# A change to a kernel

A Trainium2 kernel in raw Bass. Each change is traced through the code before it is run; then its result is given, and at the end why.

## The inputs

From the reference program:

~~~python
D_MODEL = 1024
BATCH = 1
SEQ = 256
DEPTH = 2
N_MIXERS = 2
SSM_EXPAND = 2
SSM_D_INNER = SSM_EXPAND * D_MODEL
SSM_HEADDIM = 64
SSM_N_HEADS = SSM_D_INNER // SSM_HEADDIM
SSM_N_GROUPS = 8
SSM_HEADS_PER_GROUP = SSM_N_HEADS // SSM_N_GROUPS
SSM_D_STATE = 128
SSM_CONV_K = 4
SSM_CHUNK = 128
SSM_CONV_DIM = SSM_D_INNER + 2 * SSM_N_GROUPS * SSM_D_STATE
SSM_IN_DIM = SSM_D_INNER + SSM_CONV_DIM + SSM_N_HEADS
ATTN_HEAD_DIM = 64
ATTN_N_HEADS = D_MODEL // (2 * ATTN_HEAD_DIM)
ATTN_V_DIM = 2 * ATTN_HEAD_DIM
ATTN_QKV_DIM = 3 * D_MODEL
ROT_DIM = ATTN_HEAD_DIM // 4
ROPE_THETA = 500000.0
Q_BLOCK = 128
MOE_GROUPS = 4
MOE_EXPERTS_PER_GROUP = 8
MOE_N_EXPERTS = MOE_GROUPS * MOE_EXPERTS_PER_GROUP
MOE_TOP_K = 2
MOE_D_FF = 512
MOE_BLOCK = 128
DEEPNORM_ALPHA = (2 * DEPTH) ** 0.25
DEEPNORM_BETA = (8 * DEPTH) ** -0.25
NORM_EPS = 1e-5
N_SSM_LAYERS = (DEPTH + N_MIXERS - 1) // N_MIXERS
N_ATTN_LAYERS = DEPTH // N_MIXERS
N_META = 16
EXPAND = 2
BLOCK = 128
def setup_inputs(seed=0):
    out = dict(first_inputs(seed))
    for name, value in second_inputs(seed + 1).items():
        if name != "x":
            out[name + "_2"] = value
    return out
def setup_inputs(seed=0):
    import zlib
    import numpy as np
    out = dict(_drawn_inputs(seed))
    spreads = {}
    factors = {'ssm_d': 5.437,
     'ssm_norm_w': 3.256,
     'attn_lam_k2': 3.53,
     'attn_subln_w': 5.825,
     'norm_g_2': 6.636,
     'mla_g_q_lat_2': 8.0,
     'mla_g_kv_lat_2': 8.0,
     'mla_g_qn_2': 8.0,
     'mla_g_kn_2': 8.0,
     'swa_g_qn_2': 8.0,
     'swa_g_kn_2': 8.0,
     'swa_sink_2': 8.0,
     'lru_b_a_2': 64.0,
     'lru_b_x_2': 63.924,
     'lru_conv_b_2': 8.0}
    for name, (base, spread) in spreads.items():
        noise = np.random.default_rng([zlib.crc32(name.encode()), seed]).standard_normal(out[name].shape)
        drawn = base * np.exp(spread * noise) if base else spread * noise
        out[name] = jnp.asarray(drawn.astype(out[name].dtype))
    for name, factor in factors.items():
        out[name] = (out[name] * factor).astype(out[name].dtype)
    return out
~~~

## The kernel

This version passes the check below. Parts that the changes do not touch are left out, as marked.

~~~python
import itertools
import math
from contextlib import ExitStack
import numpy as np
import concourse.bass as bass
from concourse import mybir
ALU = mybir.AluOpType
ACT = mybir.ActivationFunctionType
AXX = mybir.AxisListType.X
F32 = mybir.dt.float32
BF16 = mybir.dt.bfloat16
I32 = mybir.dt.int32
U32 = mybir.dt.uint32
U16 = mybir.dt.uint16
NSLOT = 7
CAP = 64
NE = 32
ALPHA = 4.0 ** 0.25
EPS1 = 1e-5
EPS2 = 1e-6
# ... lines 21 to 39 left out
    def __init__(self, sem, keys, after=None):
        self.sem, self.keys, self.raised, self.after = sem, list(keys), 0, after
# ... lines 42 to 46 left out
    def up(self, *key):
        assert self.keys[self.raised] == key, (self.keys[self.raised], key)
        assert not self.after or self.after.raised == len(self.after.keys)
        self.raised += 1
        return self.sem, 1
# ... lines 52 to 56 left out
    def up(self):
        self.n += 1
        return self.sem, 1
# ... lines 60 to 65 left out
        before, self.gone[id(b)], self.at[key] = self.gone.get(id(b)), gone, b
# ... lines 67 to 83 left out
def area(t, at, shape):
    n = int(np.prod(shape))
    ap = t[:, at:at + n]
    if len(shape) == 2:
        ap = ap.rearrange("p (a b) -> p a b", a=shape[0])
    elif len(shape) == 3:
        ap = ap.rearrange("p (a b c) -> p a b c", a=shape[0], b=shape[1])
    elif len(shape) == 4:
        ap = ap.rearrange("p (a b c d) -> p a b c d", a=shape[0], b=shape[1], c=shape[2])
    return ap
# ... lines 94 to 102 left out
def build(nc, A, out):
    ctx = ExitStack()
    with ctx:
        def sb(name, shape, dt=F32):
            return ctx.enter_context(nc.sbuf_tensor(name, shape, dt))
        def sem(name):
            return ctx.enter_context(nc.semaphore(name))
        def sig(name, *ranges):
            return Sig(sem(name), each(*ranges))
        def then(before, *ranges):
            return Sig(before.sem, each(*ranges), before)
        ps = [ctx.enter_context(nc.psum_tensor(f"ps{i}", [128, 512], F32)) for i in range(8)]
        ring_t = sb("ring", [128, NSLOT, 4096])
        acum_rows = nc.dram_tensor("acum_rows", (32, 256), F32, kind="Internal").ap()
        cF = sb("cF", [128, 3, 128])
        ident, triu, triS = cF[:, 0, :], cF[:, 1, :], cF[:, 2, :]
        cB = sb("cB", [128, 8, 128], BF16)
        identb, negU, mask = cB[:, 0, :], cB[:, 1:5, :], cB[:, 1, :]
        swm = sb("swm", [128, 3, 272], BF16)
        ones = sb("ones", [128, 128])
        halves = sb("halves", [128, 8])
        flags = sb("flags", [128, 2])
        col = sb("col", [128, NCOL])
# ... lines 126 to 137 stand in the diff
        def C(name, i=0, n=1):
            b = COLS[name][0]
            return col[:, b + i:b + i + n]
# ... lines 141 to 146 stand in the diff
            return w[r0:r1, c0:c1].rearrange("(k p) n -> p k n", p=128)
        def project(e, bout, lhs, rhs, ks, start=True, stop=True):
            ks = list(ks)
            for k in ks:
                i = e.matmul(bout, lhs(k), rhs(k), start=start and k == ks[0], stop=stop and k == ks[-1])
            return i
# ... lines 153 to 159 stand in the diff
        turned = Sig(sem("turned"), [(s, t, n) for s in ("x0", "m0", "f0", "m1") for t in range(2) for n in range(2)])
        xT_in = Sig(sem("xT_in"), [k for k in turned.keys if k[0] != "x0" or k[2] == 0])
# ... lines 162 to 168 left out
        dtA_in, acum_mm, dte_d, expa_e = (sig(n, range(1)) for n in ("dtA_in", "acum_mm", "dte_d", "expa_e"))
# ... lines 170 to 173 left out
        rows_out, rows_in = sem("rows_out"), [sem("rows_in0"), sem("rows_in1")]
        dec_e, dec_in = sig("dec_e", G8, range(2)), sig("dec_in", G8)
        mm_S, S0_in = sig("mm_S", G8), sig("S0_in", G8)
        mm_y, mm_off, yv_in, off_in = sig("mm_y", G8), sig("mm_off", G8), sig("yv_in", G8), sig("off_in", G8)
# ... lines 178 to 185 left out
        gat_mm, xg0, xg1 = sig("gat_mm", L2, P16, range(2)), sig("xg0", L2, P16), sig("xg1", L2, P16)
# ... lines 187 to 205 left out
        sl_var, sl_rs, sl_in = sig("sl_var", range(2)), sig("sl_rs", range(2)), sig("sl_in", range(2))
        oT_mm, oT_in = sig("oT_mm", range(2), range(2)), sig("oT_in", range(2), range(2))
        ao_mm = sig("ao_mm", range(2), range(2), range(2))
        spl_abs, spl_ln = then(dt_abs, range(1)), then(dt_ln, range(1))
        ZR = [(0, 2), (0, 0), (0, 1), (1, 2), (1, 0), (1, 1)]
        z_sq, z_var, z_rs = Sig(y_sq.sem, ZR, y_sq), Sig(y_var.sem, ZR, y_var), Sig(sem("z_rs"), ZR)
        mz_in, mzT_in = then(ygT_in, range(1)), then(cs_in, range(1))
        mx_in = then(mzT_in, range(1))
        z_in = Sig(y_norm.sem, ZR[1:], y_norm)
        z_mm = Sig(tr_y.sem, [k + (n,) for k in ZR for n in range(2 if k[0] or k[1] < 2 else 1)], tr_y)
# ... lines 216 to 222 stand in the diff
        eg_mm, eg_in = then(mm_S, range(16)), then(expa_e, range(16))
        PQ = [(u, t) for u in U8 for t in range(2 if 0 < u < 4 else 3)]
        pq_mm, pk_mm = Sig(mm_y.sem, PQ, mm_y), Sig(mm_off.sem, [k for k in PQ if k[0] < 5], mm_off)
        pq_in = Sig(sem("pq_in"), [(u, t) for u in U8 for t in range(2 if u else 3)])
        pk_in = Sig(sem("pk_in"), [k for k in pq_in.keys if k[0] < 5])
        pq_m, pk_m, kp_u = then(dte_d, range(4, 8)), then(e_sub, (4,)), sig("kp_u", range(4))
# ... lines 229 to 233 left out
        es_exp = then(nega_e, U8, range(2), range(3))
# ... lines 235 to 246 left out
        oo_in = then(yv_in, range(2), range(2))
        og_in, lr_in, lt_in = then(zs_in, G8, range(2)), then(mx_in, G8, G8), then(Bl_in, G8)
        la_in, rt_in, ix_in = then(dec_e, G8), then(S0_in, G8), then(y_rs, G8)
        class Ring:
            def __init__(self):
                self.sems = [sem(f"slot{i}") for i in range(NSLOT)] + [rows_in[0]]
                self.arrived, self.gone, self.chunks = [0] * NSLOT + [16 * 3], [None] * (NSLOT + 1), {}
                self.order = list(range(NSLOT + 1))
            def add(self, key, pieces, gone, slots=NSLOT):
                s = next(x for x in self.order if x < slots)
                self.last(s)
                self.arrived[s] += 16 * pieces
                self.chunks[key] = (s, self.arrived[s], self.gone[s])
                self.gone[s] = gone
            def last(self, s):
                self.order.remove(s)
# ... lines 263 to 269 stand in the diff
            def before(self, *key):
                return self.chunks[key][2]
        ring = Ring()
# ... lines 273 to 276 left out
            if g % 2 == 0:
                ring.add(("BC", g // 2), 1, mm_conv(g + 1, 1))
# ... lines 279 to 292 stand in the diff
        ring.add(("ao", 0), 1, ao_mm(0, 1, 1), NSLOT - 1)
        ring.add(("ao", 1), 1, ao_mm(1, 1, 1), NSLOT - 1)
        ring.gone[NSLOT - 1] = sc_mm(7, 1)
        for x in (NSLOT - 1, ring.chunks["ao", 0][0], ring.chunks["ao", 1][0]):
            ring.last(x)
        ring_moe(1)
        E = NSLOT - 2
# ... lines 300 to 331 left out
        zs, cv, cs = m(2, 2, 256), m(4, 256), m(2, 4, 256)
        xdt, xD, yv = m(2, 256), m(2, 256), m(2, 256)
        dec = m(2, 4, 128)
        segr, acT = lnb, zs[0:32, 0, 0, :]
        xde, Bl, S0 = m(256), m(128), m(256)
        m = Arena(small, 704)
# ... lines 338 to 344 left out
        S, SW, SWT = m(2, 2, 128), m(2, 2, 128), m(2, 2, 128)
        Sb = m(512).bitcast(BF16).rearrange("p (i t n) -> p i t n", i=2, t=2)
# ... lines 347 to 353 stand in the diff
        pf, lp, lam = m(2), m(2), m(4)
# ... lines 355 to 360 left out
        oT = area(big, 0, (8, 256))
        qT = [area(big, 2048, (4, 256)), area(big, 3072, (4, 256))]
        kT = [area(ring_t[:, NSLOT - 1, :], i * 1024, (4, 256)) for i in range(2)]
        m = Arena(small, 704)
        m(32)
        zss, zrs = m(3, 2), m(4)
# ... lines 367 to 369 left out
        zt = [area(work, 4608 + t * 1024, (1024,)) for t in range(3)]
# ... lines 371 to 396 left out
        gate_b, up_b, th_b, row_b = ps[0], ps[1], ps[1], ps[2:4]
# ... lines 398 to 401 left out
        ab, eb, ob = Banks(ps), Banks(ps), Banks(ps)
        def tensor_warm(e, bank, n):
            for i in range(n):
                e.matmul(bank[:, :], identb, negU.rearrange("p a b -> p (a b)"), start=True, stop=True)
# ... lines 406 to 433 left out
        def tensor_scan(e, g, part):
# ... lines 435 to 466 left out
            elif part == 2:
# ... lines 468 to 474 left out
                e.matmul(ps[6][:, 0:256], CT[:, 128:256], S0, start=True, stop=True).then_inc(*mm_off.up(g))
# ... lines 476 to 496 left out
        def tensor_router(e, l, bank, turn, idle):
            s = f"m{l}"
            if l == 0:
# ... lines 500 to 509 stand in the diff
                                   lambda k: wrt[:, l, k, :], range(4 * n, 4 * n + 4), start=n == 0, stop=n == 1)
                last.then_inc(*lg_mm.up(l, t))
        def tensor_ranks(e, l, bank, counts, idle):
            e.wait_ge(*chosen(l, 0))
            e.matmul(bank[:, 0:32], triS, mk[:, 0, :], start=True, stop=True)
            e.matmul(bank[:, 32:64], ones[:, :], mk[:, 0, :], start=True, stop=False)
            e.matmul(counts[:, 0:32], ones[:, :], mk[:, 0, :], start=True, stop=False)
            tensor_warm(e, idle, 10)
            e.wait_ge(*chosen(l, 1))
            e.matmul(bank[:, 32:64], triS, mk[:, 1, :], start=False, stop=True).then_inc(*rank_mm.up(l))
            e.matmul(counts[:, 0:32], ones[:, :], mk[:, 1, :], start=False, stop=True).then_inc(*cnt_mm.up(l))
            tensor_warm(e, idle, 6)
        def tensor_gather(e, l, s):
# ... lines 523 to 527 left out
            for i in range(2):
# ... lines 529 to 544 left out
                last.then_inc(*gat_mm.up(l, s, i))
# ... lines 546 to 552 left out
        def tensor_hidden(e, l, p):
# ... lines 554 to 558 left out
            for name, b, done in (("mg", gate_b, gate_mm), ("mu", up_b, up_mm)):
# ... lines 560 to 563 left out
                for a in range(2):
# ... lines 565 to 572 left out
                    last.then_inc(*done.up(l, p, a))
# ... lines 574 to 605 left out
        def tensor_moe(e, l):
            tensor_gather(e, l, 0)
            tensor_turn_w(e, l, 0)
            for p in P16:
                tensor_hidden(e, l, p)
                if 0 < p < NE // 2 - 1:
# ... lines 612 to 615 left out
                if p + 2 < NE // 2:
                    tensor_gather(e, l, 1 if p == 0 else p + 2)
                if p + 1 < NE // 2:
                    tensor_turn_w(e, l, p + 1)
                tensor_down(e, l, p)
# ... lines 621 to 633 stand in the diff
        X_DVE = [(t, what) for t in range(2) for what in ("x", "h", "hT", "r0", "r1")] + [(2, "shift"), (2, "back")]
        X_ACT = [(t,) for t in range(2)]
        def flag(l):
            return flags[:, l:l + 1][0:1, 0:1].bitcast(I32)
        def crowded(e, l, body, own, keys, go, v=None):
            v = e.value_load(flag(l)) if v is None else v
            paired = body is sync_crowded
            with e.If(v):
                with e.Fori(0, NE // 2 if paired else NE) as i:
# ... lines 643 to 682 left out
        def vector_crowded(e, l, i, x):
            xp, xd, xa = Sig(x_pe, X_PE), Sig(x_dve, X_DVE), Sig(x_act, X_ACT)
            for t in range(2):
# ... lines 686 to 692 left out
                for n in range(2):
                    hh = h[:, t, n * 512:(n + 1) * 512]
                    e.wait_ge(*xp(t, f"d{n}"))
                    e.tensor_tensor(hh, hh, ps[3 + n][:, :], ALU.add).then_inc(*xd.up(t, f"r{n}"))
# ... lines 697 to 699 left out
        def sync_crowded(e, l, i, x):
# ... lines 701 to 703 left out
            e.dma_start(xl[:, 0:3072], xT_rows).then_inc(x_dma, 16)
# ... lines 705 to 729 left out
        def tensor_scores(e, hd):
            hg, hh = hd // 4, hd % 4
# ... lines 732 to 751 left out
        def tensor_values(e, hd):
            hg, hh = hd // 4, hd % 4
# ... lines 754 to 787 left out
        def tensor_attention(e):
            for t in range(2):
# ... lines 790 to 794 left out
                if t == 0:
                    e.wait_ge(*xT_in("f0", 0, 1))
# ... lines 797 to 1128 left out
        def tensor_odd_first(e, name, c0, c1):
            e.wait_ge(*ring("ow", 0))
            wv = kview(8, 512)(ring.view("ow", 0))
            done, gone_in, skip = (oc_mm, oc_in, 0) if name == "oc" else (og_mm, og_in, 16)
# ... lines 1133 to 1152 left out
        def tensor_odd_gate(e, cb):
            wv = kview(8, 512)(ring.view("ow", cb))
            for j in range(2):
# ... lines 1156 to 1158 left out
                project(e, b[:, 0:256], lambda k: wv[:, k, 256 + j * 128:256 + (j + 1) * 128],
                        lambda k: xT[:, k, 16:272], range(8)).then_inc(*og_mm.up(cb, j))
# ... lines 1161 to 1203 left out
        def tensor(e):
            e.wait_ge(*zeroed("ones"))
# ... lines 1206 to 1214 left out
            e.wait_ge(*xT_in("x0", 1, 0))
# ... lines 1216 to 1225 left out
            e.wait_ge(*dtA_in(0))
# ... lines 1227 to 1262 left out
        def scalar_turned(e, s, t, n, bank):
            e.wait_ge(*turned(s, t, n))
            e.copy(xT[:, 4 * n:4 * n + 4, t * 128:(t + 1) * 128],
                   bank[:, :].rearrange("p (k t) -> p k t", k=4)).then_inc(*xT_in.up(s, t, n))
        def scalar_load_ln(e, i):
            e.dma_start(lnb[:, :, :], A["lnp"][i:i + 1, :, :].broadcast_to([128, 2, 1024])).then_inc(ln_in, 16)
        def scalar_cs(e, g):
            e.wait_ge(*conv(g, 1))
            if g > 1:
                e.wait_ge(*mm_off(g - 2))
            e.activation(cs[:, g % 2], cv, ACT.Silu).then_inc(*cs_in.up(g))
# ... lines 1274 to 1281 left out
        def scalar_mamba(e):
# ... lines 1283 to 1287 left out
            e.activation(t1, t1, ACT.Exp, scale=-1.0).then_inc(*as_.up())
            e.wait_ge(*as_())
            e.activation(t2, t1, ACT.Ln, bias=1.0).then_inc(*dt_ln.up(0))
            e.wait_ge(*acT_in(0))
            e.dma_start(acum_rows, acT).then_inc(rows_out, 16)
            e.wait_ge(*dte_d(0))
            e.activation(dte, dte, ACT.Exp).then_inc(*as_.up())
            e.activation(expa, acum, ACT.Exp).then_inc(*expa_e.up(0))
            scalar_cs(e, 0)
            e.wait_ge(rows_out, 16)
# ... lines 1298 to 1300 left out
            for g in range(8):
# ... lines 1302 to 1310 left out
                elif g == 7:
# ... lines 1312 to 1315 left out
                e.activation(xD[:, 0], yv[:, 0], ACT.Square, accum_out=ssq[:, 0:1]).then_inc(*as_.up())
                e.activation(xD[:, 1], yv[:, 1], ACT.Square, accum_out=ssq[:, 1:2]).then_inc(*y_sq.up(g))
                if g < 7:
                    scalar_cs(e, g + 1)
                    scalar_z(e, g + 1)
                e.wait_ge(*tr_y(g))
# ... lines 1322 to 1331 stand in the diff
            e.activation(s4[:, :, 4], s4[:, :, 3], ACT.Exp).then_inc(*e_exp.up(l))
        def gathered(s, i):
# ... lines 1334 to 1337 left out
        def scalar_gathered(e, l, s):
            e.wait_ge(*gat_mm(l, s, 1))
            e.copy(gathered(s, 1), row_b[1][:, :].rearrange("p (k n) -> p k n", k=4 if s < 2 else 2)
                   ).then_inc(*xg1.up(l, s))
        def scalar_turned_w(e, l, p):
            e.wait_ge(*swt_mm(l, p))
            if p > 1:
# ... lines 1345 to 1353 stand in the diff
            e.wait_ge(*rest_in(l))
            e.copy(hb[:, 1], rest).then_inc(*hb2_in.up(l))
            for p in P16:
                e.wait_ge(*gate_mm(l, p, 1))
# ... lines 1358 to 1365 stand in the diff
                if p:
                    e.wait_ge(*dn_mm(l, p - 1, 1))
                e.copy(hT, th_b[:, :].rearrange("p (f s) -> p f s", f=4)).then_inc(*hT_in.up(l, p))
                if p + 2 < NE // 2:
                    scalar_gathered(e, l, 1 if p == 0 else p + 2)
                if p + 1 < NE // 2:
                    scalar_turned_w(e, l, p + 1)
                e.wait_ge(*dn_mm(l, p, 1))
# ... lines 1374 to 1391 stand in the diff
            e.wait_ge(*qkv_mm(hg, w, t))
# ... lines 1393 to 1399 left out
        def scalar_scores(e, hd):
            i = hd % 2
            e.wait_ge(*sc_max(hd))
            for c in range(2):
                b = ab["sc", hd, c]
                e.activation(ae[i][:, c, 0:128], b[:, 0:128], ACT.Exp, bias=mxs[i][:, c, 0:1], scale=64 ** -0.5,
                             accum_out=sums[i][:, c, 0:1]).then_inc(*as_.up())
                e.activation(ae[i][:, c, 128:384], b[:, 128:384], ACT.Exp, bias=mxs[i][:, c, 1:2], scale=64 ** -0.5,
                             accum_out=sums[i][:, c, 1:2]).then_inc(*sc_exp.up(hd, c))
# ... lines 1409 to 1411 left out
        def scalar_values(e, hd):
            b = ab["av", hd]
            e.wait_ge(*av_mm(hd))
            e.copy(osb[:, hd % 4], b[:, 0:256].rearrange("p (t e) -> p t e", t=2)).then_inc(*as_.up())
            e.wait_ge(*as_())
            e.activation(b[:, 0:128], b[:, 0:128], ACT.Square, accum_out=ss[:, hd % 4, 0:1]).then_inc(*as_.up())
            e.activation(b[:, 128:256], b[:, 128:256], ACT.Square, accum_out=ss[:, hd % 4, 1:2]).then_inc(*av_in.up(hd))
        def scalar_subln(e, hg):
            for hp in range(2):
                e.wait_ge(*oT_mm(hg, hp))
                at = 4 * hg + 2 * hp
                e.activation(oT[:, at:at + 2, :], ab["oT", hg, hp][:, :].rearrange("p (h t) -> p h t", h=2),
                             ACT.Copy, scale=C("subln")).then_inc(*oT_in.up(hg, hp))
        def scalar_attention(e):
# ... lines 1426 to 1471 left out
            scalar_values(e, 7)
# ... lines 1473 to 1479 stand in the diff
            e.activation(yT[:, n, :], eb["eg", n][:, 0:272], ACT.Silu).then_inc(*eg_in.up(n))
# ... lines 1481 to 1490 left out
        def scalar_proj_kv(e, u):
            for t in range(2 if u else 3):
# ... lines 1493 to 1495 left out
                e.copy(UK[:, t, :, 0:128], kv4[:, :, 0:128] if u < 4 else two(b, 0)).then_inc(*as_.up())
                e.copy(VM if t == 2 else vb[u % 2][:, t, :, :], kv4[:, :, 128:256] if u < 4 else two(b, 256)).then_inc(*pk_in.up(u, t))
        def scalar_norm(e, i, u):
# ... lines 1499 to 1509 left out
            e.activation(squares[i][:, 0:T, :, 0:D], (UQ, UK)[i][:, 0:T, :, 0:D], ACT.Square).then_inc(*nr_sq.up(i, u))
        def scalar_turned_unit(e, i, u):
            N, RR, M = ((QN, QR, QM), (KN, KR, KM))[i]
            n = 256 if 0 < u < 4 else 272
            for j in range(3 if u < 4 else 2):
                e.wait_ge(*tu_mm(i, u, j))
                b, to = eb["tu", i, u, j], N[u % 2][:, j, :] if j < 2 else RR[u % 2]
                if u == 0:
                    e.copy(M[:, j, :, :], b[:, 256:384].rearrange("p (u t) -> p u t", u=4)[:, :, 0:16]).then_inc(*as_.up())
                if i and j == 1 and 0 < u < 4:
                    e.wait_ge(*tu_in(1, 0, 2))
                    e.copy(N[u % 2][:, :, 256:272], M[:, 0:2, u, :]).then_inc(*as_.up())
                if i and j == 2 and 0 < u:
                    e.copy(RR[u % 2][:, 256:272], M[:, 2, u, :]).then_inc(*as_.up())
                e.copy(to[:, 0:n], b[:, 0:n]).then_inc(*tu_in.up(i, u, j))
        def scalar_even_scores(e, u, j):
            e.wait_ge(*es_max(u, j))
            for t in range(3):
                r, b = (mrows(j), eb["es", u, 0, 2]) if t == 2 else (slice(0, 128), eb["es", u, j, t])
                e.activation(es[j][r, t, :], b[r, 0:272], ACT.Exp, bias=mxn[j][r, t:t + 1],
                             scale=128 ** -0.5 if u >= 4 else 192 ** -0.5,
                             accum_out=sm[j][r, t:t + 1]).then_inc(*es_exp.up(u, j, t))
# ... lines 1532 to 1538 left out
        def scalar_latent_sums(e, t):
            for s, (a0, n) in enumerate(((0, 384), (384, 256))):
                e.wait_ge(*as_())
                i = e.activation(junk[:, 0:n], lat[:, t, a0:a0 + n], ACT.Square, scale=n ** -0.5,
                                 accum_out=s2[0][:, t, s:s + 1])
                i.then_inc(*(l_sq.up(t) if s else as_.up()))
        def scalar_latent(e, s):
            n, gname, dT = ((384, "gq", cqT), (256, "gkv", ckT))[s]
            for j in range(n // 128):
                e.wait_ge(*lT_mm(s, j))
                e.activation(dT[:, j, 0:272], eb["lT", s, j][:, 0:272], ACT.Copy, scale=C(gname, j)).then_inc(*lT_in.up(s, j))
        def scalar_even(e):
            e.copy(xT[:, :, 256:272], mzT[:, :, :]).then_inc(*mx_in.up(0))
# ... lines 1552 to 1557 stand in the diff
            for t in range(2):
                for c, (a0, cols) in enumerate(((0, 512), (512, 192))):
# ... lines 1560 to 1606 left out
            e.activation(spl, spl, ACT.Exp, scale=-1.0).then_inc(*as_.up())
            e.wait_ge(*as_())
# ... lines 1609 to 1622 left out
        def scalar_odd(e):
            scalar_odd_gate(e, 0)
            for cb in range(8):
# ... lines 1626 to 1628 left out
                for x, (ki, j, r) in enumerate(each(range(2), range(2), range(2))):
                    e.wait_ge(*lr_mm(cb, x))
                    e.activation((rr, ii)[ki][i][:, j, r, 16 * r:272], eb["lr", cb, x][:, 16 * r:272], ACT.Sigmoid,
                                 bias=C(("ba", "bx")[ki], 16 * r + 2 * cb + j)).then_inc(*lr_in.up(cb, x))
# ... lines 1633 to 1635 left out
                for dst, scale, done in ((tt[i], spl, lt_in), (aa[i], sp3, la_in)):
                    for j, r in each(range(2), range(2)):
                        at = 16 * r + 2 * cb + j
                        a = e.activation(dst[:, j, r, 16 * r:272], rr[i][:, j, r, 16 * r:272], ACT.Tanh if done is lt_in else ACT.Exp,
                                         scale=scale[:, at:at + 1])
                        a.then_inc(*(done.up(cb) if j and r else as_.up()))
# ... lines 1642 to 1651 left out
        def scalar(e):
            e.dma_start(cF[:, :, :], A["cF"]).then_inc(ident_in, 16)
            e.dma_start(col[:, :], A["col"]).then_inc(consts, 16)
            e.dma_start(row[:, :], A["row"].broadcast_to([128, NROW])).then_inc(consts, 16)
            e.dma_start(cB[:, :, :].bitcast(U16), A["cB"]).then_inc(consts, 16)
# ... lines 1657 to 1664 left out
        def vector_conv(e, g, half):
# ... lines 1666 to 1668 left out
            for j in range(2):
# ... lines 1670 to 1672 left out
                e.tensor_scalar(o, b, C("conv_w", 4 * blk + 3), C("conv_b", blk), ALU.mult, ALU.add).then_inc(*vs.up())
# ... lines 1674 to 1678 left out
        def vector_mamba(e):
# ... lines 1680 to 1696 left out
            e.tensor_tensor(dtA, dt, bc(nega, 1, 2), ALU.mult).then_inc(*dtA_in.up(0))
# ... lines 1698 to 1706 left out
            for g in range(8):
                i, hs_ = g % 2, slice(4 * g, 4 * g + 4)
                x4 = ps[0][:, :].rearrange("p (t h q) -> p t h q", t=2, h=4)
                if g:
                    e.wait_ge(rows_in[g % 2], 16 * ((g + 1) // 2))
                    e.wait_ge(*mm_y(g - 1))
                    for t in range(2):
                        for hh in range(4):
# ... lines 1715 to 1717 left out
                            a.then_inc(*(dec_d.up(g, t) if hh == 3 else vs.up()))
# ... lines 1719 to 1747 left out
                e.wait_ge(*mm_off(g))
# ... lines 1749 to 1763 left out
        def vector_residual(e, acc, t, done, last=None):
            for n in range(2):
                hh = h[:, t, n * 512:(n + 1) * 512]
                e.wait_ge(*done(t, n))
                i = e.scalar_tensor_tensor(out=hh, in0=hh, scalar=ALPHA, in1=acc[t][n][:, :], op0=ALU.mult, op1=ALU.add)
                i.then_inc(*(last if last and t and n else vs.up()))
        def vector_ln(e, s, t, acc=None, done=None):
            for n in range(2):
                hh = h[:, t, n * 512:(n + 1) * 512]
                if acc:
                    e.wait_ge(*done(t, n))
# ... lines 1775 to 1777 left out
                e.bn_stats(st[:, t, n, :], hh).then_inc(*vs.up())
# ... lines 1779 to 1851 left out
        def vector_lists(e, l, s):
            iota64 = R("iota")[:, 0:64]
            if s > 4:
                e.wait_ge(*gat_mm(l, s - 3, 1))
# ... lines 1856 to 1868 left out
        def vector_gathered(e, l, s):
            e.wait_ge(*gat_mm(l, s, 0))
            e.tensor_copy(gathered(s, 0), row_b[0][:, :].rearrange("p (k n) -> p k n", k=4 if s < 2 else 2)
                          ).then_inc(*xg0.up(l, s))
        def vector_moe(e, l):
# ... lines 1874 to 1900 left out
            for p in P16:
# ... lines 1902 to 1908 left out
                if p + 2 < NE // 2:
                    vector_gathered(e, l, 1 if p == 0 else p + 2)
                    vector_weights(e, l, p + 2)
                if p % 2 and p + 3 < NE // 2:
                    vector_lists(e, l, p + 3)
                e.wait_ge(*dn_mm(l, p, 0))
# ... lines 1915 to 1923 stand in the diff
            e.wait_ge(*vs())
# ... lines 1925 to 1985 left out
        def vector_attention(e):
            for t in range(2):
                vector_ln(e, "f0", t)
            e.wait_ge(late, 64)
            e.tensor_tensor(lp[:, 0:1], C("lamv", 0), C("lamv", 1), ALU.mult).then_inc(*vs.up())
            e.tensor_tensor(lp[:, 1:2], C("lamv", 2), C("lamv", 3), ALU.mult).then_inc(*lp_in.up(0))
# ... lines 1992 to 2023 left out
        def vector_subln(e, hg):
            e.wait_ge(*sl_rs(hg))
# ... lines 2026 to 2028 left out
        def vector_meta_sum(e, x, dst, parts, done):
            for j, part in enumerate(parts):
# ... lines 2031 to 2036 left out
                a.then_inc(*(done if done and j == 3 else vs.up()))
        def vector_rms_var(e, s, t):
            e.wait_ge(*z_sq(s, t))
            e.scalar_tensor_tensor(out=zrs[:, t:t + 1], in0=zss[:, t, 0:1], scalar=EPS2, in1=zss[:, t, 1:2], op0=ALU.add,
# ... lines 2041 to 2047 stand in the diff
            for n in range(2):
                e.wait_ge(*z_mm(s, t, n))
                e.tensor_tensor(xT[:, 4 * n:4 * n + 4, c0:c0 + nt],
                                eb["z", s, t, n][:, :].rearrange("p (k t) -> p k t", k=4)[:, :, 0:nt],
                                bc(C(gname, 4 * n, 4), 2, nt), ALU.mult).then_inc(*zT_in.up(s, t, n))
        def vector_latent_var(e, t):
            e.wait_ge(*l_sq(t))
            e.tensor_scalar(s2[0][:, t, :], s2[0][:, t, :], EPS2, None, ALU.add).then_inc(*l_var.up(t))
        def vector_latent(e, t):
# ... lines 2057 to 2059 left out
            if t == 2:
                e.wait_ge(*cleared(0))
            for u in (range(4) if t == 2 else range(1)):
                r, to = (slice(0, 16), mrows(u)) if t == 2 else (slice(0, 128), slice(0, 128))
                e.tensor_copy(kp[to, t, :], lat[r, t, 640:704]).then_inc(*(kp_in.up(0) if t == 1 else vs.up()))
# ... lines 2065 to 2067 left out
        def vector_norm(e, i, u):
# ... lines 2069 to 2076 left out
            e.tensor_scalar(ss2, ss2, 1.0 / D, EPS2, ALU.mult, ALU.add).then_inc(*nr_var.up(i, u))
# ... lines 2078 to 2101 left out
        def vector_even_scores(e, u, j):
            wide = u >= 4
            scale = 128 ** -0.5 if wide else 192 ** -0.5
# ... lines 2105 to 2109 left out
            if wide:
                snk = R("sink")[:, 2 * (u - 4) + j:2 * (u - 4) + j + 1]
                e.tensor_scalar(mxn[j], mxn[j], scale, snk, ALU.mult, ALU.max).then_inc(*vs.up())
# ... lines 2113 to 2119 left out
            else:
                e.tensor_scalar(mxn[j], mxn[j], -scale, None, ALU.mult).then_inc(*es_max.up(u, j))
# ... lines 2122 to 2136 left out
        def vector_pq_meta(e, u):
            e.wait_ge(*pq_mm(u, 2))
            vector_meta_sum(e, None, UQ[0:16, 2, :, 0:128],
# ... lines 2140 to 2146 stand in the diff
                vector_meta_sum(e, hh[0:16], hh[0:16], [b[32 * j:32 * j + 16, :] for j in range(4)], eo_in.up(n, t))
        def vector_even(e):
# ... lines 2149 to 2218 left out
        def vector_odd_conv(e, cb):
# ... lines 2220 to 2222 left out
            for j in range(2):
# ... lines 2224 to 2226 left out
                e.tensor_scalar(o, b, C("lconv_w", 4 * n + 2), C("lconv_b", n), ALU.mult, ALU.add).then_inc(*vs.up())
# ... lines 2228 to 2264 left out
        def vector_odd(e):
# ... lines 2266 to 2276 left out
            for n in range(2):
                for t in range(2):
                    hh = h[:, t, n * 512:(n + 1) * 512]
                    e.wait_ge(*oo_mm(8, n, t))
                    e.tensor_tensor(hh, hh, eb["oo", t, n][:, :], ALU.add).then_inc(*oo_in.up(n, t))
# ... lines 2282 to 2290 stand in the diff
            vector_moe(e, 0)
            vector_attention(e)
# ... lines 2293 to 2298 left out
        def pool_rsqrt(e, x, before, done):
            n = halves[:, 0:int(np.prod(x.shape[1:]))]
            if len(x.shape) == 3:
                n = n.rearrange("p (a b) -> p a b", a=x.shape[1])
            e.wait_ge(*before)
            e.tensor_tensor(x, x, n[0:x.shape[0]], ALU.pow).then_inc(*done)
# ... lines 2305 to 2313 stand in the diff
                pool_rsqrt(e, ss, sl_var(hg), sl_rs.up(hg))
# ... lines 2315 to 2320 stand in the diff
            e.wait_ge(*gs())
            e.memset(cqT[:, 0, 287:288], 0.0).then_inc(*cleared.up(0))
            pool_rsqrt(e, rs_[:, 0:1], ln_var("f1", 0), ln_rs.up("f1", 0))
            pool_rsqrt(e, zrs[:, 0:1], z_var(0, 0), z_rs.up(0, 0))
            pool_rsqrt(e, rs_[:, 1:2], ln_var("f1", 1), ln_rs.up("f1", 1))
            pool_rsqrt(e, zrs[:, 1:2], z_var(0, 1), z_rs.up(0, 1))
            for t in (2, 0, 1):
                pool_rsqrt(e, s2[0][:, t, :], l_var(t), l_rs.up(t))
            for u in range(5):
                T = 2 if 0 < u < 4 else 3
                if u:
                    pool_rsqrt(e, s2[0][:, 0:T], nr_var(0, u), nr_rs.up(0, u))
                if u < 4:
                    e.wait_ge(*kp_in(0))
# ... lines 2335 to 2351 left out
        def sync_moe(e, l):
            for p in P16:
                for name, w in (("mg", A["wg"]), ("mu", A["wu"]), ("md", A["wd"])):
                    for a in range(2):
                        if ring.before(name, l, p, a) == lg_mm(l, 1):
                            e.wait_ge(rows_out, 16 * (l + 2))
# ... lines 2358 to 2361 left out
        def sync(e):
            e.dma_start(h[:, 0:2, :], A["x"].rearrange("a (t p) d -> p (a t) d", p=128)).then_inc(x_in, 16)
            for half, done in ((1, (first_in, 16)), (0, ring("w", 0))):
                c = slice(256 * half, 256 * half + 256)
                e.dma_start(kview(8, 512)(ring.view("w", 0))[:, :, c], A["w_xz0"][half]
                            .rearrange("p (k n) -> p k n", k=8)).then_inc(done[0], 16)
                if half:
                    e.dma_start(wdt.rearrange("p k n -> p (k n)"), A["wdt"]).then_inc(consts, 16)
                    sync_load(e, A["w_bc"][0], "BC", 0)
# ... lines 2371 to 2378 stand in the diff
                if g % 2 == 0:
                    sync_load(e, A["w_bc"][g // 2], "BC", g // 2)
            for k0 in (0, 8):
                for n in range(2):
                    sync_load(e, A["ssm_out"][k0 // 4 + n], "wo", k0, n)
            sync_moe(e, 0)
            for hg, w in QKV_LOADS:
                sync_load(e, A["w_qkv"][3 * hg + w], "qkv", hg, w)
                if (hg, w) == (1, 2):
                    sync_crowds(e, 0)
            for n in range(2):
                sync_load(e, A["attn_out"][n], "ao", n)
            sync_moe(e, 1)
            sync_load(e, A["w_lat0"], "lat", 0)
            sync_load(e, A["w_lat1"], "lat", 1)
# ... lines 2394 to 2548 left out
~~~

## The check

Each version is built for the chip and then run in the instruction-level simulator with its race detector on. The run must end, and the outputs must be finite and agree with the reference within bounds. A version can fail by a data race, a semaphore race, a deadlock, NaN or inf, wrong values, a read of memory that it has not written, or a refusal by the build. The simulator fills memory that was never written with NaN and refuses most reads of bytes that still belong to an earlier tile. The race detector takes semaphore waits and drains, with what follows from them, as order. Queue order serves between TensorE's matmuls and transposes, except in the row-tile case below; on another engine it does not order a compute instruction's write after an earlier compute instruction's read, whatever the distance. It also counts as data races, when nothing orders them, two engines on one PSUM bank and 32-partition quadrant, reads included; two matmuls from different row tiles of one tiling mode into one bank and quadrant; and two Pool instructions in which different Q7 cores both read or both write the same 16 partitions, the cores being counted from each operand's start partition. A wait on an engine's compute instruction covers its earlier compute instructions. Most reads of SBUF or PSUM bytes last written under another tensor's name are refused, padding included.

## Change 1, to the kernel above

~~~diff
--- before.py
+++ after.py
@@ -126,12 +126,12 @@
         row = sb("row", [128, NROW])
         posi = sb("posi", [128, 2], I32)
         wrt = sb("wrt", [128, 2, 8, 36])
-        h = sb("h", [128, 3, 1024])
-        xl = sb("xl", [128, 5120])
-        xT = xl[:, 0:3072].rearrange("p (k t) -> p k t", k=8)
-        lnb = xl[:, 3072:5120].rearrange("p (i d) -> p i d", i=2)
+        h = sb("h", [128, 2, 1024])
+        xl = sb("xl", [128, 4096])
+        xT, hm = xl[:, 0:3072].rearrange("p (k t) -> p k t", k=8), xl[:, 3072:4096]
         xT_rows = nc.dram_tensor("xT_rows", (128, 3072), F32, kind="Internal").ap()
         mzT = sb("mzT", [128, 8, 16])
+        lnb = sb("lnb", [128, 2, 1024])
         big = sb("big", [128, 16 * 272])
         work = sb("work", [128, 7680])
         small = sb("small", [128, 704])
@@ -141,6 +141,8 @@
         def R(name):
             b, w = ROWS[name]
             return row[:, b:b + w]
+        def hrows(t):
+            return h[:, t, :] if t < 2 else hm
         def kview(k, n, n0=0, w=None):
             return lambda v: v[:, 0:k * n].rearrange("p (k n) -> p k n", k=k)[:, :, n0:n0 + (w or n)]
         def src(w, r0, r1, c0, c1):
@@ -153,7 +155,7 @@
         G8, U8, H8 = range(8), range(8), range(8)
         x_in, ident_in, first_in = sem("x_in"), sem("ident_in"), sem("first_in")
         consts, late, ln_in, small_in, stored = sem("consts"), sem("late"), sem("ln_in"), sem("small_in"), sem("stored")
-        zeroed = sig("zeroed", ("ones", "xT", "meta"))
+        zeroed = sig("zeroed", ("ones", "xT"))
         vs, as_, gs = Steps(sem("dve_step")), Steps(sem("act_step")), Steps(sem("pool_step"))
         xT_v = sig("xT_v", range(2))
         NORMS = [(s, t) for s in ("m0", "f0", "m1", "f1") for t in range(2)]
@@ -216,7 +218,8 @@
         zT_in = Sig(gated.sem, [k + (n,) for k in ZR[1:] for n in range(2)], gated)
         lat_mm = Sig(out_mm.sem, each((2, 0, 1), range(2)), out_mm)
         lat_in, lat_m = then(mz_in, range(2), range(2)), then(off_in, range(2))
-        kp_in, cleared = then(dtA_in, range(1)), then(sl_rs, range(1))
+        kp_in, hm_zero = then(dtA_in, range(1)), then(sl_rs, range(1))
+        cleared = then(hm_zero, range(1))
         l_sq, l_var, l_rs, l_in = (sig(n, (2, 0, 1)) for n in ("l_sq", "l_var", "l_rs", "l_in"))
         LT = [(0, 0), (0, 1), (0, 2), (1, 0), (1, 1)]
         lT_mm, lT_in = Sig(sem("lT_mm"), LT), Sig(sem("lT_in"), LT)
@@ -263,7 +266,7 @@
                 self.order.append(s)
             def view(self, *key):
                 s = self.chunks[key][0]
-                return xl[:, 0:4096] if s == NSLOT else ring_t[:, s, :]
+                return xl[:, :] if s == NSLOT else ring_t[:, s, :]
             def __call__(self, *key):
                 s, n, _ = self.chunks[key]
                 return self.sems[s], n
@@ -279,14 +282,13 @@
         for k0 in (0, 8):
             for n in range(2):
                 ring.add(("wo", k0, n), 1, out_mm(k0, 1, n))
-        LAST8 = 13
         def ring_moe(l):
             ring.last(NSLOT)
             ring.gone[NSLOT] = lg_mm(l, 1)
             for p in P16:
                 for name, done in (("mg", gate_mm), ("mu", up_mm), ("md", dn_mm)):
                     for a in range(2):
-                        ring.add((name, l, p, a), 1, done(l, p, a), NSLOT + (p < LAST8 or p == LAST8 and name == "mg"))
+                        ring.add((name, l, p, a), 1, done(l, p, a), NSLOT + 1)
         ring_moe(0)
         for hg, w in QKV_LOADS:
             ring.add(("qkv", hg, w), 1, qkv_mm(hg, w, 1), NSLOT - 1)
@@ -347,7 +349,7 @@
         xgT, sg, hs, hT = m(2, 8, 256), m(512), m(512), m(4, 128)
         rest = xgT[:, 1].rearrange("p k n -> p (k n)").rearrange("p (t n) -> p t n", t=2)
         ys, hb = area(big, 0, (1024,)), big[:, 1024:4096].bitcast(BF16).rearrange("p (i t n) -> p i t n", i=3, t=2)
-        mzt, mst = area(big, 1024, (1024,)), small[:, 696:700]
+        mst = small[:, 696:700]
         gx, hx, hTx = area(big, 2048, (512,)), area(big, 2560, (512,)), area(big, 3072, (4, 128))
         m = Arena(small, 704)
         cosT, sinT, ang, a2 = m(2, 8), m(2, 8), m(2, 8), m(2, 8)
@@ -500,10 +502,18 @@
                 e.wait_ge(late, 64)
             for t in range(2):
                 if t:
-                    tensor_warm(e, idle, 4)
+                    if l == 0:
+                        e.wait_ge(*mzT_in(0))
+                    tensor_warm(e, idle, 4 if l else 2)
                 for n in range(2):
                     e.wait_ge(*ln_out(s, t, n))
                     tensor_turn(e, s, t, n, turn[n])
+                if l == 0 and t == 0:
+                    e.wait_ge(*mz_in(0))
+                    for k in range(8):
+                        last = e.transpose(idle[:, k * 16:k * 16 + 16], hm[0:16, k * 128:(k + 1) * 128],
+                                           ident[0:16, 0:16])
+                    last.then_inc(*z_mm.up(0, 2, 0))
                 for n in range(2):
                     e.wait_ge(*xT_in(s, t, n))
                     last = project(e, bank[t][:, 0:36], lambda k: xT[:, k, t * 128:(t + 1) * 128],
@@ -621,13 +631,7 @@
             v = e.value_load(flag(l))
             tensor_spread(e, l, NE // 2 - 1)
             if l == 0:
-                e.wait_ge(*mz_in(0))
-                for k in range(8):
-                    last = e.transpose(gate_b[:, k * 16:k * 16 + 16], mzt[0:16, k * 128:(k + 1) * 128],
-                                       ident[0:16, 0:16])
-                last.then_inc(*z_mm.up(0, 2, 0))
-                tensor_warm(e, row_b[0], 6)
-                e.wait_ge(*mzT_in(0))
+                tensor_warm(e, row_b[0], 9)
             e.wait_ge(*moe_res(l))
             crowded(e, l, tensor_crowded, x_pe, X_PE, x_go_pe, v)
         X_PE = [(t, what) for t in range(2) for what in ("u", "T", "d0", "d1")]
@@ -1322,10 +1326,26 @@
                 e.activation(ygT[:, 2 * g, :], ps[4][:, 0:256], ACT.Copy, scale=C("norm_w", 2 * g)).then_inc(*as_.up())
                 e.activation(ygT[:, 2 * g + 1, :], ps[4][:, 256:512], ACT.Copy,
                              scale=C("norm_w", 2 * g + 1)).then_inc(*ygT_in.up(g))
+            e.wait_ge(late, 64)
+            e.wait_ge(*mm_off(6))
+            e.activation(cs[0:16, 0].rearrange("p a b -> p (a b)"), hm[0:16], ACT.Square, scale=1.0 / 32,
+                         accum_out=mst[0:16, 0:1]).then_inc(*z_sq.up(0, 2))
+            e.wait_ge(*z_rs(0, 2))
+            e.activation(hm[0:16], hm[0:16], ACT.Copy, scale=mst[0:16, 0:1]).then_inc(*mz_in.up(0))
         def scalar_mixed(e, l, turn):
             for t in range(2):
                 for n in range(2):
                     scalar_turned(e, f"m{l}", t, n, turn[n])
+                if l == 0 and t == 0:
+                    e.wait_ge(*z_mm(0, 2, 0))
+                    for k in range(8):
+                        e.activation(mzT[:, k, :], ps[6][:, k * 16:k * 16 + 16], ACT.Copy,
+                                     scale=C("ng0", k)).then_inc(*(mzT_in.up(0) if k == 7 else as_.up()))
+            e.wait_ge(*xT_in(f"m{l}", 1, 1))
+            if l == 0:
+                e.wait_ge(*zeroed("xT"))
+            e.dma_start(xT_rows, xl[:, 0:3072]).then_inc(rows_out, 16)
+            scalar_load_ln(e, 2 * l + 1)
             e.wait_ge(*g_sub(l))
             e.activation(gl[:, :, 0:4], gl[:, :, 0:4], ACT.Exp).then_inc(*g_exp.up(l))
             e.wait_ge(*e_sub(l))
@@ -1345,9 +1365,6 @@
                 e.wait_ge(*spr_mm(l, p - 2))
             e.copy(SWT[:, p % 2, :, :], swt_b(p)[:, 0:256].rearrange("p (t n) -> p t n", t=2)).then_inc(*swt_in.up(l, p))
         def scalar_moe(e, l):
-            for n in range(2):
-                e.wait_ge(*xT_in(f"m{l}", 1, n))
-            e.dma_start(xT_rows, xl[:, 0:3072]).then_inc(rows_out, 16)
             e.copy(hb[:, 0], h[:, 0:2, :]).then_inc(*hb1_in.up(l))
             scalar_gathered(e, l, 0)
             scalar_turned_w(e, l, 0)
@@ -1358,8 +1375,6 @@
                 if p:
                     e.wait_ge(*hs_in(l, p - 1))
                 e.activation(sg, gate_b[:, :], ACT.Silu).then_inc(*silu_in.up(l, p))
-                if p == LAST8:
-                    scalar_load_ln(e, 2 * l + 1)
                 if p == 1:
                     scalar_gathered(e, l, 2)
                 e.wait_ge(*th_mm(l, p))
@@ -1374,18 +1389,6 @@
                 if p:
                     e.wait_ge(*spr_mm(l, p - 1))
                 e.copy(ys[:, 512:1024], row_b[1][:, :]).then_inc(*ys1.up(l, p))
-                if l == 0 and p == NE // 2 - 3:
-                    e.wait_ge(*gat_mm(0, NE // 2 - 1, 1))
-                    e.activation(mzt[0:16], h[0:16, 2, :], ACT.Square, scale=1.0 / 32,
-                                 accum_out=mst[0:16, 0:1]).then_inc(*z_sq.up(0, 2))
-                elif l == 0 and p == NE // 2 - 2:
-                    e.wait_ge(*z_rs(0, 2))
-                    e.activation(mzt[0:16], h[0:16, 2, :], ACT.Copy, scale=mst[0:16, 0:1]).then_inc(*mz_in.up(0))
-            if l == 0:
-                e.wait_ge(*z_mm(0, 2, 0))
-                for k in range(8):
-                    e.activation(mzT[:, k, :], gate_b[:, k * 16:k * 16 + 16], ACT.Copy,
-                                 scale=C("ng0", k)).then_inc(*(mzT_in.up(0) if k == 7 else as_.up()))
             e.wait_ge(*moe_res(l))
             crowded(e, l, scalar_crowded, x_act, X_ACT, x_go_act)
         def scalar_qkv(e, hg, w, t):
@@ -1473,7 +1476,7 @@
             scalar_subln(e, 1)
         def scalar_square(e, s, t, n):
             e.wait_ge(*(eo_in(n, t) if s else ln_out("f1", t, n)))
-            e.activation(zt[t][:, n * 512:(n + 1) * 512], h[:, t, n * 512:(n + 1) * 512], ACT.Square, scale=1.0 / 32,
+            e.activation(zt[t][:, n * 512:(n + 1) * 512], hrows(t)[:, n * 512:(n + 1) * 512], ACT.Square, scale=1.0 / 32,
                          accum_out=zss[:, t, n:n + 1]).then_inc(*(z_sq.up(s, t) if n else as_.up()))
         def scalar_gate(e, n):
             e.wait_ge(*eg_mm(n))
@@ -1552,6 +1555,8 @@
             for t in range(2):
                 for n in range(2):
                     scalar_square(e, 0, t, n)
+            e.wait_ge(*hm_zero(0))
+            e.dma_start(hm[0:16], A["meta"]).then_inc(late, 16)
             e.dma_start(rt[:, 0:576], A["rope"]).then_inc(small_in, 16)
             e.wait_ge(*lat_m(1))
             scalar_latent_sums(e, 2)
@@ -1915,9 +1920,6 @@
                 if p:
                     e.wait_ge(*spr_mm(l, p - 1))
                 e.tensor_copy(ys[:, 0:512], row_b[0][:, :]).then_inc(*ys0.up(l, p))
-                if l == 0 and p == NE // 2 - 3:
-                    e.wait_ge(*z_sq(0, 2))
-                    e.tensor_scalar(mst[0:16, 0:1], mst[0:16, 0:1], EPS2, None, ALU.add).then_inc(*z_var.up(0, 2))
             for t in range(2):
                 vector_residual(e, macc, t, lambda t, n: last_mm(l, n, t),
                                 moe_res.up(l) if t else None)
@@ -2041,7 +2043,7 @@
                                    op1=ALU.add).then_inc(*z_var.up(s, t))
         def vector_rms_rows(e, s, t):
             e.wait_ge(*z_rs(s, t))
-            e.tensor_scalar(zt[t], h[:, t, :], zrs[:, t:t + 1], None, ALU.mult).then_inc(*z_in.up(s, t))
+            e.tensor_scalar(zt[t], hrows(t), zrs[:, t:t + 1], None, ALU.mult).then_inc(*z_in.up(s, t))
         def vector_rms_turned(e, s, t):
             gname, nt = ("ng0", "ng1")[s], (128, 128, 16)[t]
             c0 = 128 * t if s == 0 else (16, 144, 0)[t]
@@ -2140,7 +2142,9 @@
                             [two(eb["pq", u, 2][32 * j:32 * j + 16], 0) for j in range(4)], pq_m.up(u))
         def vector_even_res(e, n, t):
             e.wait_ge(*eo_mm(n, 8, t, 0))
-            hh, b = h[:, t, n * 512:(n + 1) * 512], eb["eo", n, t]
+            hh, b = hrows(t)[:, n * 512:(n + 1) * 512], eb["eo", n, t]
+            if t == 2:
+                e.wait_ge(late, 80)
             if t < 2:
                 e.tensor_tensor(hh, hh, b[:, :], ALU.add).then_inc(*eo_in.up(n, t))
             else:
@@ -2282,9 +2286,9 @@
         def vector(e):
             e.memset(ones[:, :], 1.0).then_inc(*zeroed.up("ones"))
             e.memset(halves[:, :], -0.5).then_inc(*vs.up())
-            e.memset(xT[:, :, 256:384], 0.0).then_inc(*zeroed.up("xT"))
-            e.memset(h[:, 2, :], 0.0).then_inc(*zeroed.up("meta"))
             vector_mamba(e)
+            e.wait_ge(*z_sq(0, 2))
+            e.tensor_scalar(mst[0:16, 0:1], mst[0:16, 0:1], EPS2, None, ALU.add).then_inc(*z_var.up(0, 2))
             for t in range(2):
                 vector_ln(e, "m0", t, oacc[t], lambda t, n: out_mm(8, t, n))
             vector_route(e, 0, (ps[0], ps[2]))
@@ -2305,9 +2309,9 @@
         def gpsimd(e):
             for g in range(8):
                 pool_rsqrt(e, rsg[:, 0:2], y_var(g), y_rs.up(g))
+            pool_rsqrt(e, mst[0:16, 0:1], z_var(0, 2), z_rs.up(0, 2))
             for t in range(2):
                 pool_rsqrt(e, rs_[:, t:t + 1], ln_var("m0", t), ln_rs.up("m0", t))
-            pool_rsqrt(e, mst[0:16, 0:1], z_var(0, 2), z_rs.up(0, 2))
             for t in range(2):
                 pool_rsqrt(e, rs_[:, t:t + 1], ln_var("f0", t), ln_rs.up("f0", t))
             for hg in range(2):
@@ -2315,6 +2319,7 @@
             for t in range(2):
                 pool_rsqrt(e, rs_[:, t:t + 1], ln_var("m1", t), ln_rs.up("m1", t))
             e.wait_ge(*last_mm(1, 1, 1))
+            e.memset(hm, 0.0).then_inc(*hm_zero.up(0))
             e.memset(kp[:, 2, :], 0.0).then_inc(*gs.up())
             e.memset(cqT[:, :, 272:288], 0.0).then_inc(*gs.up())
             e.memset(ckT[:, :, 272:288], 0.0).then_inc(*gs.up())
@@ -2371,8 +2376,7 @@
             for g in range(1, 8):
                 sync_load(e, A["w_xz"][g - 1], "w", g)
                 if g == 1:
-                    e.wait_ge(*zeroed("meta"))
-                    e.dma_start(h[0:16, 2, :], A["meta"]).then_inc(late, 16)
+                    e.dma_start(hm[0:16], A["meta"]).then_inc(late, 16)
                     e.dma_start(posi[:, :], A["pos"]).then_inc(late, 16)
                     e.dma_start(wrt[:, :, :, :].rearrange("p l k n -> p (l k n)"), A["wr"]).then_inc(late, 16)
                     e.dma_start(swm[:, :, :].bitcast(U16), A["swm"]).then_inc(late, 16)
~~~

### Trace

1. The hunks in order.
- Buffers: `h` goes from 3 to 2 planes. `xl` goes from 5120 to 4096 columns, with `hm = xl[:, 3072:4096]`. `lnb` becomes its own tensor.
- `hrows(t)` picks `h` or `hm`.
- `zeroed` has keys ("ones", "xT") instead of three.
- `hm_zero` is inserted after `sl_rs`, and `cleared` now follows it.
- Ring: slot 7 views all of `xl`. `LAST8` is gone, so every MoE chunk may use slot 7.
- `mzt` is removed; `mst` stays at small 696:700.
- `tensor_router`: waits on `mzT_in(0)` and `mz_in(0)`, plus eight transposes of `hm` into `idle`. `tensor_moe` loses the same transposes and both waits.
- Scalar: the meta Square and Copy come at the end of `scalar_mamba`. The mzT copies, the wait on `zeroed("xT")`, the `xT_rows` DMA and the `lnb` load move into `scalar_mixed`. The MoE copies of these go.
- `scalar_square`, `vector_rms_rows` and `vector_even_res` use `hrows`. The meta reload raises `late` to 80.
- Vector: the memsets of `xT[:, :, 256:384]` and `h[:, 2, :]` are removed. The `mst` add comes after `vector_mamba`.
- Pool: `z_rs(0, 2)` moves ahead of "m0", and a memset of `hm` follows `last_mm(1, 1, 1)`.
- Sync: meta now lands in `hm`, without a wait on `zeroed("meta")`.

2. Space. `h` loses 1024 floats per partition, `xl` loses 1024, and `lnb` adds 2048. Net growth is 0 bytes, so the allocation total is unchanged.

3. Is the first meta use ordered? Sync issues four DMAs on `late` at g == 1: `hm`, `posi`, `wrt`, `swm`, which is 64. Scalar has `e.wait_ge(late, 64)` before the Square, so all four have landed. The Trainium skill says that intermediate counts of a shared DMA semaphore prove nothing, but 64 is the full total here. The first landing in `hm` overwrites nothing printed as earlier.

4. Is the Square's output area free? It writes `cs[0:16, 0]`, 4 × 256 = 1024 elements, matching `hm[0:16]`. Plane 0 last serves g = 6, and `e.wait_ge(*mm_off(6))` is the same gate that `scalar_cs` uses before reusing a plane. `mst` at 696:700 is in the tensor `small`, whose mamba arena stands in omitted lines (300 to 331), so overlap there cannot be settled.

5. Do the meta signals keep their builder order? `z_sq` follows `y_sq`, whose eight raises are in the g loop above it. ZR starts with (0, 2), and that is the first key raised by scalar, vector and Pool. `z_var` comes after `vector_mamba`. Pool's `pool_rsqrt(e, mst...)` waits on `z_var(0, 2)`. Vector waits `z_sq(0, 2)`, then adds EPS2. Scalar waits `z_rs(0, 2)`, then scales `hm` in place. The chain Square, add, pow, Copy is complete, and it also orders the in-place write after the Square's read.

6. Does the router handshake close? Tensor at t = 0: turns "m0", 0 for n = 0 and 1, waits `mz_in(0)`, transposes `hm`, raises `z_mm(0, 2, 0)`. Scalar at t = 0: both `scalar_turned` calls, then a wait on `z_mm`, then eight copies from `ps[6]`, the last raising `mzT_in(0)`. Tensor continues with `xT_in(s, 0, n)`, already given by scalar before the copies, and at t = 1 waits `mzT_in(0)`. No engine waits on a later action of its peer, so this pair makes progress. The `idle` argument is passed in an omitted line; whether it is `ps[6]` is not printed. Transposes of [16, 128] with a 16 × 16 identity give [128, 16] fp32, which is legal.

7. What does scalar meet next? At t = 1 it serves the two turns, then:
`e.wait_ge(*xT_in(f"m{l}", 1, 1))`
`if l == 0: e.wait_ge(*zeroed("xT"))`
`e.dma_start(xT_rows, xl[:, 0:3072])`.
Who raises `zeroed` for "xT"? Vector now prints only `e.memset(ones[:, :], 1.0).then_inc(*zeroed.up("ones"))`, followed by `halves`, which raises `vs`. The line `e.memset(xT[:, :, 256:384], 0.0).then_inc(*zeroed.up("xT"))` is deleted, and no hunk adds another.

8. Could an omitted line raise it? Omitted lines are the same in both versions. Before the change, the three keys were raised by three printed vector lines: "ones", "xT", "meta". `up` asserts `self.keys[self.raised] == key` and then adds one. A further `up("xT")` anywhere would have met a different key, or an index past the end, in the passing build. So no hidden raise exists. "xT" is the second key, so its wait asks for a count of 2 (the call itself is in an omitted line, but `up` raises the semaphore by one per key). The semaphore reaches 1 and stays there.

9. Following the stall. Scalar never passes this wait, so the `xT_rows` DMA is never issued and `rows_out` stays at 16 after the `acum_rows` transfer. Sync's wait for 16 × (0 + 2) = 32, before the slot 7 load of MoE layer 0, never passes. `g_exp(0)` and `e_exp(0)` are never raised, so routing stops; tensor then waits on `weighted`. Nothing lies on the wake path: the blocked engine is scalar, and the missing increment has no issuer at all. This holds on every schedule.

10. The missing memset also leaves `xT[:, :, 256:384]` without its zeros, and `xT_rows` would read those bytes. That DMA sits behind the blocked wait, so it is not reached. Readers of columns 256:272 in the mamba phase, if any, are in omitted lines; the printed first writer is `scalar_even`.

11. Ring and late `hm`. Slot 7 is released by `lg_mm(l, 1)`, and PE's `hm` transposes precede that; the `rows_out` wait guards the row dump. Later, `e.wait_ge(*last_mm(1, 1, 1))` precedes the Pool memset, scalar waits `hm_zero(0)` before reloading meta, and vector waits `late` at 80 before t = 2. `late` is fed by five DMAs in all, which matches. This part is consistent.

12. `lnb` load. It replaces the table only after `xT_in("m0", 1, 1)`, which follows the "m0" LN output, so the old table has been read. No fault is found there.

13. Weighing. The certain fault is `e.wait_ge(*zeroed("xT"))` in `scalar_mixed`, whose increment was removed with the memset. The unseen `mst` overlap is only possible. The forecast is that the run stops with scalar waiting on `zeroed`, with sync, vector and tensor behind it.

Verdict before the run: it deadlocks (chance of passing: 3 in 100).

### Result

The version deadlocked.

~~~text
DeadlockException: Deadlock detected!
simulate(): machine quiescent with 23 timeline(s) still parked — deadlock:
  core 0 I-10536: parked on SemWait { wait: SyncWait { sync_type: semaphore, id: 108, ant_name: Some("zeroed"), wait_mode: sem_ge_imm, wait_value: Some(2), wait_reg: None }, receive_overhead_ns: 4 }
  core 0 I-11949: parked on SemWait { wait: SyncWait { sync_type: semaphore, id: 115, ant_name: Some("ln_var"), wait_mode: sem_ge_imm, wait_value: Some(3), wait_reg: None }, receive_overhead_ns: 35 }
  core 0 I-6916: parked on SemWait { wait: SyncWait { sync_type: semaphore, id: 145, ant_name: Some("rows_out"), wait_mode: sem_ge_imm, wait_value: Some(32), wait_reg: None }, receive_overhead_ns: 0 }
[cut]
~~~

## Trying a fix

Steps 7 to 9 found this fault: the wait on `zeroed` for 2 is scalar's `zeroed("xT")`, and the `rows_out` wait for 32 is sync's behind it. The deleted memset must return, because the dump also reads those columns. The message is cut.

~~~diff
--- before.py
+++ after.py
@@ -2287,4 +2287,5 @@
             e.memset(ones[:, :], 1.0).then_inc(*zeroed.up("ones"))
             e.memset(halves[:, :], -0.5).then_inc(*vs.up())
+            e.memset(xT[:, :, 256:384], 0.0).then_inc(*zeroed.up("xT"))
             vector_mamba(e)
             e.wait_ge(*z_sq(0, 2))
~~~

The memset supplies the second `zeroed` increment before any wait that needs it and writes the columns that `xT_rows` reads. It stays inside `xl[:, 0:3072]`, so `hm` is untouched, and it stands where the passing version had it. The key order "ones", "xT" holds. The remaining risk is a fault that the stall hid: `mst` at small 696:700 may overlap the mamba arena, whose lines are left out, or the crowded path may use `hm`'s columns. Chance of passing: 85 in 100.

The patched version passed the check.

The run confirms that the restored memset ends the stall and that no hidden fault fails this check, the `mst` placement included; whether the run takes the crowded path, which stands under `e.If(v)`, is not printed, so the run does not settle that path. The patched version was not run on a chip. The patch cures the fault and adds no other order. It gives up one part of the change, the removal of that memset.

## Why change 1 failed

The rule comes from the code: `up` adds one per key, so the increments issued to a semaphore must add up to at least the value that a wait asks for.

Before the change the memset wrote the columns and gave the second increment. The row dump waited on `xT_in` for "m0", which follows `ln_out` from `vector`, and the memset stands earlier on that engine.

The unwritten columns were a second fault, behind the stall. The check refuses a read of memory that the version has not written, and `xl[:, 0:3072]` holds columns 256:384 of every `k`. Dropping the new wait would therefore end the stall and expose that read.

A chip would hang too (not run); the hang page of the Trainium skill names unsatisfiable semaphore waits as a usual cause.

The trace in hindsight. The forecast was right. Steps 7 and 8 decided it: the deleted raise, then the key order in `up` that rules out a hidden one. Step 9's wanted value of 32 on `rows_out` matches the message; the 16 held comes from the code, since the message does not print it.

Step 1 is false where it says that the wait on `zeroed("xT")` moves into `scalar_mixed`: the diff removes no such wait elsewhere, so the wait is new.

Step 10 is false in "the printed first writer is `scalar_even`": slot 7 views `xl[:, :]`, and layer 0's MoE chunks take their slots in turn with slot 7 among them, so a load into it comes before `scalar_even`.

Step 6 left `idle` open and step 4 left the `mst` overlap open. The patched version keeps both arrangements, so neither fails this check.

To carry over. When a change adds a wait on a one-time signal, or removes an instruction that raises one, count the increments left against the value that each wait asks for. Where the removed instruction was an initialising write, check as well that later reads still find the bytes it filled.
